# A change to a kernel

A Trainium2 kernel in Tile. Each change is traced through the code before it is run; then its result is given, and at the end why.

## The inputs

From the reference program:

~~~python
D_MODEL = 1024
BATCH = 1
SEQ = 256
DEPTH = 2
GRID_W = 64
CTX_LEN = 256
CHUNK = 64
NORM_EPS = 1e-6
N_MOD = 9
D_FF = 2816
SHORT_CONV = 5
A_HEADS = 4
A_DK = 128
A_DV = 128
A_QKV = A_HEADS * (2 * A_DK + A_DV)
B_CH = 512
B_SHORT = 3
B_EMB = 33
B_FFN = 64
B_INNER_MLPS = 2
B_WINDOW_SHIFT = 0.05
B_DECAY_SHORT_PCT = 0.3
B_DECAY_LONG_PCT = 1.5
B_DECAY_TARGET = 1e-2
C_HEADS = 8
C_HEADDIM = 64
C_GROUPS = 2
C_STATE = 64
C_INNER = C_HEADS * C_HEADDIM
C_XBC = C_INNER + 2 * C_GROUPS * C_STATE
D_HEADS = 4
D_DK = 64
D_DV = 128
D_RANK = 16
D_GATE_NORM = 16.0
N_BRANCH = 4
BRANCH_W = 512
IN_SIZES = (A_QKV, A_HEADS * A_DV, 2 * A_HEADS, 2 * A_HEADS,
            3 * B_CH,
            C_INNER, C_XBC, 2 * C_HEADS,
            D_HEADS * (2 * D_DK + D_DV), D_HEADS * D_DV, 2 * D_RANK,
            N_BRANCH * D_MODEL)
N_IN = sum(IN_SIZES)
kernel_name = 'hybrid_quad_mixer_prefix_dit'
~~~

The reference program's inputs, by name, type and shape:

~~~text
x: float32 [1, 256, 1024]
c: float32 [1, 1024]
ctx: float32 [1, 256, 1024]
c_ctx: float32 [1024]
w_ada: float32 [2, 1024, 9216]
b_ada: float32 [2, 9216]
norm_w: float32 [2, 3, 1024]
ffn_up: float32 [2, 2, 1024, 5632]
ffn_down: float32 [2, 2, 2816, 1024]
w_in: float32 [2, 1024, 10560]
gdn_conv: float32 [2, 5, 1536]
gdn_a_log: float32 [2, 2, 4]
gdn_dt_bias: float32 [2, 2, 4]
gdn_norm: float32 [2, 128]
hy_conv_w: float32 [2, 3, 3, 512]
hy_conv_b: float32 [2, 3, 512]
hy_w1: float32 [2, 33, 64]
hy_b1: float32 [2, 64]
hy_w2: float32 [2, 2, 64, 64]
hy_b2: float32 [2, 2, 64]
hy_wout: float32 [2, 64, 2048]
hy_freq: float32 [2, 64]
hy_bias: float32 [2, 2, 512]
ssd_conv_w: float32 [2, 5, 768]
ssd_conv_b: float32 [2, 768]
ssd_a_log: float32 [2, 2, 8]
ssd_dt_bias: float32 [2, 2, 8]
ssd_d: float32 [2, 8]
ssd_norm: float32 [2, 512]
gla_gk_w: float32 [2, 2, 16, 256]
gla_gk_b: float32 [2, 2, 256]
gla_norm: float32 [2, 128]
w_branch: float32 [2, 4, 512, 1024]
w_out: float32 [2, 1024, 1024]
final_norm: float32 [1024]
~~~

## The kernel

This version passes the check below. Parts that the changes do not touch are left out, as marked.

~~~python
# ... lines 1 to 3 stand in the diff
import concourse.bass as bass
import concourse.tile as _tile
from concourse import mybir
from concourse.bass_utils import run_bass_kernel_spmd as _run
F32 = mybir.dt.float32
F32R = mybir.dt.float32r
I32 = mybir.dt.int32
AF = mybir.ActivationFunctionType
ALU = mybir.AluOpType
AX = mybir.AxisListType
PSUM = bass.MemoryType.PSUM
D = 1024
KT = 8
# ... lines 17 to 19 left out
CTX, LAT = 0, 1
ORD = ([0, 1, 2, 3], [1, 0, 3, 2])
C_QKV, C_GG, C_BD, C_HY, C_Z, C_XBC, C_DT, C_GQ, C_GK, C_GV, C_GLG, C_LR, C_MG = (
    0, 1536, 2048, 2064, 3600, 4112, 4880, 4896, 5152, 5408, 5920, 6432, 6464)
def consts():
    p = np.arange(128)[:, None]
    f = np.arange(128)[None, :]
    b = lambda m: m.astype(np.float32)
# ... lines 28 to 43 left out
    c = np.zeros((128, 128), np.float32)
    c[:, :32] = b((p % 32) == np.arange(32)[None, :])
# ... lines 46 to 48 left out
def dft_consts():
    t = np.arange(256)[:, None].astype(np.float64)
    k = np.arange(256)[None, :].astype(np.float64)
    th = 2 * np.pi * ((t * k) % 512) / 512
    F = np.concatenate([np.cos(th), -np.sin(th)], 1)
    F[:, 256] = np.where(np.arange(256) % 2 == 0, 1.0, -1.0)
    ph = 2 * np.pi * ((255 - 2 * np.arange(128)[:, None]) * k % 1024) / 1024
    top = np.sin(np.pi * (127.5 - np.arange(128)))
    C = np.concatenate([np.cos(ph), np.sin(ph)], 1)
# ... lines 58 to 61 left out
    return F.astype(np.float32), C.astype(np.float32), Ci.astype(np.float32)
def hyena_consts():
    f32 = np.float32
    l = 256
    t = np.linspace(0.0, 1.0, l, dtype=f32)[:, None]
    bands = 16
    ang = f32(2.0 * math.pi) * np.arange(l, dtype=f32)[:, None] / f32(l)
    fr = np.linspace(1e-4, bands - 1, bands, dtype=f32)[None, :]
    z = np.concatenate([t, np.cos(fr * ang), -np.sin(fr * ang)], -1).astype(f32)
    mx = math.log(1e-2) / 0.3
    mn = math.log(1e-2) / 1.5
    deltas = np.abs(np.linspace(mn, mx, 512, dtype=f32))
    win = (np.exp(-t * deltas[None, :]) + f32(0.05)).astype(f32)
    return np.ascontiguousarray(z.T), win
def group_consts():
    r = np.arange(128)[:, None] % 32
    ok = r < 24
    blk = ok & (r % 4 == np.arange(4)[None, :])
    sel = ok & (r // 4 == np.arange(6)[None, :])
    return np.concatenate([blk, sel], 1).astype(np.float32)
def const_inputs():
# ... lines 83 to 85 left out
    return {"cmats": np.stack([C[n] for n in CMATS]), "dftF": F, "dftC": Fc, "dftI": Fi, "hyz": zT, "hywin": win, "grp": group_consts()}
ORDER = [["k", "g0", "q", "v", "xbc", "gg", "z", "gla", "b0", "glg", "g2", "b2", "hy0", "hy1", "g3", "b3", "g1", "b1"],
         ["k", "q", "g0", "v", "gg", "xbc", "z", "gla", "glg", "g2", "b0", "b2", "hy0", "g3", "b3", "hy1", "g1", "b1"]]
PACE = [{"WP": 0.15, "gdn_a0": -0.17, "gdn_a0.2": -0.19, "gdn_a1": 3.85, "gdn_a2": 3.29, "gdn_a5.7": 0.79, "gdn_a6": 1.88,
# ... lines 90 to 93 left out
         "i_bm": 0, "i_ce": 1, "i_cvh": 1, "i_cz": 1, "i_dg": 0, "i_hy": 0, "i_q3": 1, "slack": 24.48, "ssd0": 0.86,
         "ssd2": 7.89, "ssd2.7": 5.7, "ssd5": 0.6, "ssd5.1": 0.92, "ssd5.2": 0.82, "ssd5.3": 0.67, "to_chan0.11":
         0.97},
        {"CS": 1.09, "WP": 0.15, "gdn_a0.3": 2.26, "gdn_a1.1": 2.9, "gdn_a3": 1.93, "gdn_a3.0": 3.25, "gdn_a4.0": -4,
# ... lines 98 to 100 left out
         "hyena1": 4.83, "hyena1.2": -7.61, "hyena2.1": -1.66, "hyena3": 6.61, "hyena3.1": -5.46, "i_L": 0, "i_Sh": 1,
         "i_Td": 1, "i_W": 1, "i_bd": 0, "i_bm": 1, "i_ce": 1, "i_cz": 1, "i_gr": 1, "i_hy": 1, "i_scr": 1, "slack":
         18.6, "ssd0": 1.27, "ssd2.2": 4.09, "ssd2.3": 3.66, "ssd3.0": 2.44, "ssd3.1": 5.41, "ssd4": 1.7,
         "to_chan0.0": 1.17, "to_chan0.10": 1.09, "to_chan0.4": 2.98, "to_chan0.8": 1.8},
        {"i_acts": 1, "n_ga01": 3, "n_ga02": 1, "n_ga10": 3, "n_ga11": 1, "n_gb01": 1, "n_gb02": 3, "n_gb10": 2, "n_gb11": 2,
# ... lines 106 to 111 stand in the diff
        self.n = 0
        E = es.enter_context
        self.pc = E(tc.tile_pool(name="pc", bufs=1))
        self.px = E(tc.tile_pool(name="px", bufs=1))
        self.ph = E(tc.tile_pool(name="ph", bufs=1))
        self.pw = E(tc.tile_pool(name="pw", bufs=1))
        self.ps = E(tc.tile_pool(name="ps", bufs=1))
        self.pt = E(tc.tile_pool(name="pt", bufs=1))
        self.pg = E(tc.tile_pool(name="pg", bufs=1))
        self.pp = E(tc.tile_pool(name="pp", bufs=1, space=PSUM))
        self.HP = 500
        self.np, self.nw, self.part = 0, 0, 'f'
        self.pace = self.gen('n_pace0', 56)
        self.NS, self.NF, self.WP, self.CS = 34, 5, 0.15, 1.1
        self.pin = True
        self.setup()
    def after(self):
        return self.tc.issue_after(self.last_act.ins)
    def nm(self, s="t"):
        self.n += 1
        return f"{s}{self.n}"
    def slot(self, s="s", dt=F32, shape=(128, 512)):
        return self.ps.tile(list(shape), dt, name=self.nm(s), tag="s", bufs=self.NS)
    def fslot(self, s="f"):
        return self.ps.tile([128, 512], F32, name=self.nm(s), tag="f", bufs=self.NF)
    def park(self, t, src=None):
        d = self.nc.dram_tensor(self.nm("pk"), (128, 512), F32).ap()
# ... lines 139 to 145 left out
    def small(self, shape, s="sm", dt=F32, bufs=8):
        return self.pt.tile(list(shape), dt, name=self.nm(s), tag="sm%d" % int(np.prod(shape[1:])), bufs=bufs)
    def psum(self, tag="mm", shape=(128, 512)):
        tag = {"A": "x", "B": "x"}.get(tag, tag)
        return self.pp.tile(list(shape), F32, name=self.nm("p" + tag), tag=tag, bufs={"mm": 4, "x": 4}[tag])
    def setup(self):
        nc, I = self.nc, self.I
        self.cm = self.pc.tile([128, len(CMATS), 128], F32, name="cmats")
        for i, n in enumerate(CMATS):
            setattr(self, n, self.cm[:, i, :])
# ... lines 156 to 159 left out
        self.scr = [self.nc.dram_tensor(f"scr{i}", (2, 4, 4, 128, 32), F32).ap() for i in range(4)]
    def rsqrt(self, x, shape, out=None, extra=None):
        nc = self.nc
        sh = list(shape)
        y = self.small(sh, "rq") if out is None else out
# ... lines 165 to 167 left out
        for _ in range(3):
# ... lines 169 to 172 left out
    def raw(self, src, shape):
        nc = self.nc
        t = self.pw.tile([128, 1024], F32, name=self.nm("raw"), tag="raw", bufs=3)
        v = t[:, : int(np.prod(shape[1:]))].rearrange("p (a b) -> p a b", a=shape[1])
        if self.pin:
            self.pin = False
            with self.tc.issue_after(self.last_ld.ins):
# ... lines 180 to 183 left out
    def wchunk(self, src, nk, ncol):
# ... lines 185 to 187 left out
        hi = self.pw.tile([128, 1024], F32R, name=self.nm("wh"), tag="wh", bufs=3)
        lo = self.pw.tile([128, 1024], F32R, name=self.nm("wl"), tag="wl", bufs=3)
        h = hi[:, :n].rearrange("p (a b) -> p a b", a=nk)
        l = lo[:, :n].rearrange("p (a b) -> p a b", a=nk)
        hold = self.nw < self.gen('n_hold', 2)
        with self.tc.issue_after(self.gate.ins) if hold else self.tc.high_priority(offset=self.gen('n_hp', 250)):
# ... lines 194 to 202 left out
    def split(self, x, hi, lo, eng="act"):
        nc = self.nc
        if eng == "act":
            nc.scalar.activation(hi, x, AF.Copy)
        elif eng == "pool":
            nc.gpsimd.tensor_scalar(hi, x, 1.0, 1.0, op0=ALU.mult, op1=ALU.mult)
        else:
            nc.vector.tensor_copy(hi, x)
        nc.vector.tensor_tensor(lo, x, hi.bitcast(F32), op=ALU.subtract)
    def dense_T(self, *a, pump=False, fill=iter(()), every=1):
        n = 0
        for _ in self.dense_T_g(*a):
# ... lines 215 to 220 left out
    def dense_T_g(self, w, rhs, t0, t1, evac, cw=256, later={}):
        nc = self.nc
        nk = len(rhs)
        ncols = w.shape[1]
        for c in range(0, ncols, cw):
            nj = min(cw, ncols - c) // 128
            ps = [None] * nj
            for k0 in range(0, nk, 4):
                kn = min(4, nk - k0)
                h, l = self.wchunk(w[k0 * 128:(k0 + kn) * 128, c:c + nj * 128], kn, nj * 128)
                for j in range(nj):
# ... lines 232 to 234 left out
                    tj = later.get(c // 128 + j, t0)
                    o = ps[j][:, :t1 - tj]
                    for k in range(kn):
                        rh, rl = rhs[k0 + k]
                        st, sp = k0 + k == 0, k0 + k == nk - 1
                        nc.tensor.matmul(o, h[:, k, js], rh[:, tj:t1], start=st, stop=False)
# ... lines 241 to 244 left out
                yield kn * sum(t1 - later.get(c // 128 + j, t0) for j in range(nj)) * 3 / 2400
    def xtile(self, k):
        return self.px.tile([128, 512], F32, name=self.nm("x"), tag=f"x{k}", bufs=1)
    def spill_x(self, t0):
        self.xd = [self.nc.dram_tensor(self.nm("xs"), (128, 512), F32).ap() for _ in range(KT)]
        for k in range(KT):
            self.nc.scalar.dma_start(self.xd[k][:, t0:], self.xT[k][:, t0:])
    def reload_x(self, t0, k0):
        for k in range(k0, k0 + 2):
            self.xT.append(self.xtile(k))
            self.nc.sync.dma_start(self.xT[k][:, t0:], self.xd[k][:, t0:])
    def load_x(self):
        nc, I = self.nc, self.I
# ... lines 258 to 266 left out
        for k in range(KT):
# ... lines 268 to 272 left out
            if k % 2:
                nc.scalar.activation(self.xT[k], ps, AF.Copy)
# ... lines 275 to 280 left out
    def start(self):
        nc, I = self.nc, self.I
# ... lines 283 to 285 left out
        wb, ada, coef, ws, ps = {}, {}, {}, {}, [None] * 4
        def load(b):
            wb[b] = [self.slot("aw") for _ in range(4)]
# ... lines 289 to 295 left out
        def split(q):
            r = ws[q]
            hi = self.pw.tile([128, 1024], F32R, name=self.nm("wh"), tag="wh", bufs=3)
            lo = self.pw.tile([128, 1024], F32R, name=self.nm("wl"), tag="wl", bufs=3)
            nc.gpsimd.tensor_scalar(hi, r, 1.0, 1.0, op0=ALU.mult, op1=ALU.mult)
            nc.vector.tensor_tensor(lo, r, hi.bitcast(F32), op=ALU.subtract)
            ws[q] = hi, lo
        def mod(b):
            p = ada[b] = self.psum("x")
            for m in range(2):
                for k in range(KT):
# ... lines 307 to 313 stand in the diff
            p, s = ada[b], wb[b]
            for m in range(2):
                nc.tensor.transpose(p[:, 256 + m * 128:384 + m * 128], s[:, m * 128:m * 128 + 128], self.ident)
            c = self.pc.tile([128, 3, 2], F32, name=f"c0{b}")
            v = p[:, 256:512].rearrange("p (m g s) -> p m s g", m=2, g=4)[:, :, 0:2]
# ... lines 319 to 322 left out
        def up_mm(k, js):
            hi, lo = [x.rearrange("p (k c) -> p k c", k=2)[:, k % 2] for x in ws[k // 2]]
            rh, rl = self.h[k]
            for j in js:
# ... lines 327 to 329 left out
                nc.tensor.matmul(ps[j], hi[:, cs], rh, start=k == 0, stop=False)
                nc.tensor.matmul(ps[j], lo[:, cs], rh, start=False, stop=False)
                nc.tensor.matmul(ps[j], hi[:, cs], rl, start=False, stop=k == KT - 1)
# ... lines 333 to 351 left out
        for _ in range(2):
            self.norm_u(0, 512)
        split(0)
        mod_t(1)
        load(3)
        for k in range(KT):
# ... lines 358 to 362 left out
            if k % 2 == 0 and k + 2 < KT:
                split(k // 2 + 1)
# ... lines 365 to 370 left out
        list(ng)
# ... lines 372 to 374 left out
            ev_a(j, ps[j])
        for j in range(2):
            ev_g(j, ps[2 + j])
        return acts
# ... lines 379 to 385 stand in the diff
            o += p.shape[0]
        yield
        ps = self.psum("B")
        nc.tensor.transpose(ps[:, :R], t[:R, :], self.ident[:R, :R])
        v = self.pc.tile([128, R], F32, name=name)
        nc.vector.tensor_copy(v, ps[:, :R])
# ... lines 392 to 398 stand in the diff
        nc.scalar.dma_start(t[16:88, :], I["b_ada"][0].rearrange("(r p) -> r p", p=128))
        nc.scalar.dma_start(t[88:112, :], I["norm_w"][0].rearrange("i (k p) -> (i k) p", p=128))
        self.pick = self.pc.tile([128, 2, 32], F32, name="pick")
        nc.gpsimd.memset(self.pick, 0.0)
        for st in range(2):
            nc.gpsimd.memset(self.pick[:, st, st:st + 1], 1.0)
# ... lines 405 to 408 left out
        for l in range(2):
            self.mods.append(self.pc.tile([128, 9, KT, 2], F32, name=f"mods{l}"))
            self.Am.append(self.pc.tile([128, 3, KT, 2], F32, name=f"Am{l}"))
            self.half.append(self.pc.tile([128, 3, KT, 2], F32, name=f"half{l}"))
        yield
        nc.scalar.activation(t[:16, :], t[:16, :], AF.Silu)
        yield
        ps = self.psum("A")
# ... lines 417 to 422 left out
        self.vA.append(v)
        yield
    def load_vA(self, l):
        I = self.I
        self.vA.append((yield from self.load_rows([I["b_ada"][l].rearrange("(r p) -> r p", p=128),
                                       I["norm_w"][l].rearrange("i (k p) -> (i k) p", p=128)], f"vA{l}")))
    def ada(self):
        nc, I = self.nc, self.I
        todo = [(l, m, k) for l in range(2) for m in range(0 if l else 2, 9) for k in range(KT)]
        def load(n):
            l, m, k = todo[n]
            w = [self.fslot("aw") for _ in range(2)]
            for i in range(2):
                with self.tc.issue_after(self.last_ld.ins):
# ... lines 437 to 439 left out
        for n, (l, m, k) in enumerate(todo):
            w, nxt = nxt, load(n + 1) if n + 1 < len(todo) else None
            if k == 0:
                acc = [[self.ps.tile([128, 256], F32, name=self.nm("aa"), tag="gt", bufs=16) for _ in range(4)] for _ in range(2)]
            for g in range(4):
                for st in range(2):
                    x, c, a = w[g // 2][:, g % 2 * 256:g % 2 * 256 + 256], self.cond2[:, k, st:st + 1], acc[st][g]
                    if k == 0:
                        nc.vector.tensor_scalar(a, x, c, None, op0=ALU.mult)
                    else:
                        nc.vector.scalar_tensor_tensor(a, x, c, a, op0=ALU.mult, op1=ALU.add)
            if k == KT - 1:
                ps = self.psum("x")
                for st in range(2):
# ... lines 454 to 460 stand in the diff
                self.ada_flush()
            yield
        self.ada_flush()
    def ada_flush(self):
        if self.ada_last:
            self.ada_end(*self.ada_last)
            self.ada_last = None
    def ada_end(self, l, m, s):
        nc = self.nc
        self.ada_done = (l, m)
        pt = self.psum("x")
        for q in range(2):
            nc.tensor.transpose(pt[:, q * 128:q * 128 + 128], s[:, q * 128:q * 128 + 128], self.ident)
        v = pt[:, :256].rearrange("p (q g s) -> p q g s", q=2, g=4)
        bias = self.vA[l][:, m * 8:m * 8 + 8].rearrange("p (g q) -> p q g", q=2)
        for st in range(2):
            dst = self.mods[l][:, m, :, st].rearrange("p (g q) -> p q g", q=2)
            nc.vector.tensor_tensor(dst, v[:, :, :, st], bias, op=ALU.add)
        i = m // 3
        if m % 3 == 1:
            nw = self.vA[l][:, 72 + i * 8:72 + i * 8 + 8]
            for st in range(2):
                nc.vector.scalar_tensor_tensor(self.Am[l][:, i, :, st], self.mods[l][:, m, :, st], 1.0, nw,
# ... lines 484 to 486 left out
    def pump(self, n=1):
        with self.tc.issue_after(self.gate.ins):
            for _ in range(n):
                next(self.ada_it, None)
    def need_ada(self, l, m):
        while self.ada_done < (l, m):
# ... lines 493 to 496 left out
    def sq_add(self, k, t0, t1):
        nc = self.nc
        if k == 0:
            self.acc = self.pt.tile([128, 512], F32, name=self.nm("acc"), tag="acc", bufs=1)
# ... lines 501 to 504 left out
        if k == KT - 1:
            for c in range(t0, t1, 256):
                nc.scalar.activation(t[:, c:c + 256], self.xT[k][:, c:c + 256], AF.Square)
            self.accs.append(t)
# ... lines 509 to 511 left out
    def rstd_tok(self, t0, t1):
        nc = self.nc
        nt = (t1 - t0) // 128
        ps = self.psum("A")
        for t in range(nt):
            for n, a in enumerate(self.accs):
# ... lines 518 to 522 left out
    def norm_r(self, t0, t1):
# ... lines 524 to 528 left out
        ps = self.psum("B")
        for t in range(nt):
            nc.tensor.matmul(ps[:, t0 + t * 128:t0 + t * 128 + 128], rbv[:, t, :], self.ident, start=True, stop=True)
        self.us = []
        self.ups = ps
        yield
    def norm_u(self, t0, t1):
        k = len(self.us)
        if k < KT:
            u = self.slot("u")
            self.gate = self.nc.vector.tensor_tensor(u[:, t0:t1], self.xT[k][:, t0:t1], self.ups[:, t0:t1], op=ALU.mult)
            self.us.append(u)
    def coef(self, l, i):
        return lambda k: (self.Am[l][:, i, k], self.mods[l][:, 3 * i, k])
    def norm(self, l, i, t0, t1):
        list(self.norm_r(t0, t1))
        list(self.norm_g(self.coef(l, i), t0, t1, self.gen(f"n_ua{l}{i}", 3)))
    def norm_g(self, coef, t0, t1, ua=3):
# ... lines 547 to 550 left out
        for k in range(KT):
# ... lines 552 to 556 left out
            for st in range(t0 // 256, t1 // 256):
                sl = slice(st * 256, st * 256 + 256)
                A, B = [x[:, st:st + 1] for x in coef(k)]
# ... lines 560 to 566 left out
    def resid(self, k, ps, coef, t0, t1, fin=True):
        nc = self.nc
        for st in range(t0 // 256, t1 // 256):
# ... lines 570 to 574 left out
    def up_evac(self, acts, t0, t1):
# ... lines 576 to 580 left out
        def ev_g(jj, ps):
            s = sil[jj]
            nc.vector.tensor_tensor(s[:, t0:t1], s[:, t0:t1], ps, op=ALU.mult)
            hi, lo = self.slot("ah", F32R), self.slot("al", F32R)
# ... lines 585 to 588 left out
        I = self.I
        up, down = I["ffn_up"][l, j], I["ffn_down"][l, j]
        n, n0, ne = 0, self.gen(f"n_ms{l}{j}", 2 if l + j == 0 else 14), self.gen(f"n_me{l}{j}", 2)
        for f0, f1 in ((0, 12), (12, NFF)):
# ... lines 593 to 612 left out
        nc, I = self.nc, self.I
# ... lines 614 to 636 left out
        nc, I = self.nc, self.I
# ... lines 638 to 657 left out
    def dense_tok_g(self, w, tiles, evac):
        nc = self.nc
        ncols = w.shape[1]
        for c in range(0, ncols, 256):
            ps = {}
            for k0 in (0, 4):
                h, l = self.wchunk(w[k0 * 128:(k0 + 4) * 128, c:c + 256], 4, 256)
                for b in range(0, len(tiles), 2):
                    if k0 == 0:
                        ps[b] = self.psum("mm")
                    for i, t in enumerate(tiles[b:b + 2]):
                        o = ps[b][:, i * 256:i * 256 + 256]
                        ts = slice(t * 128, t * 128 + 128)
                        for k in range(4):
                            rh, rl = self.h[k0 + k]
                            st = k0 + k == 0 and i == 0
# ... lines 674 to 680 left out
    def scalars(self, l):
        nc, I = self.nc, self.I
# ... lines 683 to 688 left out
        hi = self.pw.tile([128, 1024], F32R, name=self.nm("wh"), tag="wh", bufs=3)
        lo = self.pw.tile([128, 1024], F32R, name=self.nm("wl"), tag="wl", bufs=3)
        nc.gpsimd.tensor_scalar(hi[:, :512], raw[:, :512], 1.0, 1.0, op0=ALU.mult, op1=ALU.mult)
        nc.vector.tensor_tensor(lo[:, :512], raw[:, :512], hi[:, :512].bitcast(F32), op=ALU.subtract)
        ps = self.psum("A")
# ... lines 694 to 702 left out
        pt = self.psum("A")
# ... lines 704 to 706 left out
        T = lambda n, sh: self.pt.tile([128] + list(sh), F32, name=self.nm(n), tag=n, bufs=1)
# ... lines 708 to 721 left out
        nc.scalar.activation(e, e, AF.Exp, scale=-1.0)
        nc.scalar.activation(e, e, AF.Ln, bias=1.0)
# ... lines 724 to 731 left out
        pg = self.psum("A")
# ... lines 733 to 735 left out
        es = T("es", (288,))
# ... lines 737 to 765 left out
    def sums(self):
        nc = self.nc
        ps = self.psum("A")
        A = [self.slot("cs"), self.slot("cs")]
# ... lines 770 to 779 left out
        X, Y = self.slot("cx", F32R), self.slot("cy", F32R)
# ... lines 781 to 805 left out
        ps = [self.psum(tag), self.psum(tag)]
# ... lines 807 to 810 left out
        nc.vector.tensor_tensor(e, e, ps[1], op=ALU.min)
# ... lines 812 to 834 left out
        ps = self.psum(tag)
# ... lines 836 to 838 left out
    def gdn_a(self, l):
        nc = self.nc
        T = lambda n, sh, b=1: self.pt.tile([128] + list(sh), F32, name=self.nm(n), tag=n, bufs=b)
# ... lines 842 to 902 left out
        L, X = [], []
# ... lines 904 to 912 left out
        for j in range(31):
            row = X[j // 16][:, j % 16, 0:j + 1]
# ... lines 915 to 941 left out
        for t in range(4):
            def bd(srcs, n):
                s = self.slot(n)
                nc.gpsimd.memset(s, 0.0)
                for q in range(4):
                    ps_ = slice(32 * q, 32 * q + 32)
                    eng = nc.scalar.copy if (q % 2 or self.own('i_bd', 0)) else nc.vector.tensor_copy
# ... lines 949 to 980 left out
    def gdn_b(self, l, last):
# ... lines 982 to 985 left out
        T = lambda n, sh, b=1: self.pt.tile([128] + list(sh), F32, name=self.nm(n), tag=n, bufs=b)
# ... lines 987 to 1010 left out
        S = [None, None]
# ... lines 1012 to 1080 left out
    def rms(self, ss, width, scale=None):
# ... lines 1082 to 1145 left out
    def ssd(self):
# ... lines 1147 to 1149 left out
        tiles = sorted(z)
# ... lines 1151 to 1169 left out
        T = lambda n, sh: self.pt.tile([128] + list(sh), F32, name=self.nm(n), tag=n, bufs=1)
# ... lines 1171 to 1202 left out
        for t in tiles:
# ... lines 1204 to 1207 left out
            W = []
# ... lines 1209 to 1261 left out
    def gla(self, l, tiles):
        nc, I = self.nc, self.I
# ... lines 1264 to 1293 left out
        T = lambda n, sh: self.pt.tile([128] + list(sh), F32, name=self.nm(n), tag=n, bufs=1)
# ... lines 1295 to 1298 left out
        st, W, qz = [None] * 4, [None] * 4, [None] * 4
# ... lines 1300 to 1359 left out
        for d in range(2):
            for step in range(3):
                t, tn = ORD[d][step], ORD[d][step + 1]
# ... lines 1363 to 1403 left out
    def sin_layer(self, ps, bcol, fcol, out=None):
        nc = self.nc
        np_ = ps.shape[0]
        T = lambda n_: self.slot(n_)[0:np_, 0:256]
        x = T("hyx")
        nc.vector.tensor_scalar(x, ps, bcol, fcol, op0=ALU.add, op1=ALU.mult)
# ... lines 1410 to 1414 left out
        c2 = float(np.float32(0.0019350051879882812))
# ... lines 1416 to 1424 left out
    def hy_load(self, l):
        nc, I = self.nc, self.I
        T = lambda n, sh: self.pt.tile(list(sh), F32, name=self.nm(n), tag=n, bufs=1)
# ... lines 1428 to 1470 left out
        for _ in range(2):
# ... lines 1472 to 1476 left out
        nc, I = self.nc, self.I
# ... lines 1478 to 1502 left out
    def G_dft(self):
        nc = self.nc
        for l, hf, o, S, Dd in self.hySD:
            dr = [nc.dram_tensor(self.nm("gdr"), (128, 512), F32).ap() for _ in range(3)]
            self.hyG[l, hf, o] = dr
            A, B = self.slot("gA"), self.slot("gB")
# ... lines 1509 to 1513 left out
            pn = self.psum("x")
# ... lines 1515 to 1525 left out
    def norm_G(self, l, i, t0, t1):
        n = 3 * len(self.hySD)
        G, r = self.G_dft(), self.norm_r(t0, t1)
        with self.tc.manual_schedule(engines={mybir.EngineType.PE}):
# ... lines 1530 to 1549 left out
        ps = self.psum("B")
# ... lines 1551 to 1584 left out
    def hyena(self, l, last):
        nc, I = self.nc, self.I
# ... lines 1587 to 1591 left out
        for hf in range(2):
            y += [(self.slot("yh", F32R), self.slot("yl", F32R)) for _ in range(2)]
            G = self.G_load(l, hf)
# ... lines 1595 to 1668 left out
    def gates(self, l, k, t0, g):
        nc, I = self.nc, self.I
        wg = I["w_in"][l][:, C_MG + k * D:C_MG + (k + 1) * D]
        first = self.mg[0] is None
        def ev(j, ps):
# ... lines 1674 to 1677 left out
            for st in range(t0 // 256, 2):
                g[j, st] = self.ps.tile([128, 256], F32, name=self.nm("gt"), tag="gt", bufs=16)
                nc.scalar.activation(g[j, st], ps[:, st * 256 - t0:st * 256 - t0 + 256], AF.Tanh, scale=0.5)
        yield from self.dense_T_g(wg, self.h, t0, 512, ev)
    def branch(self, l, k, g, t0):
        nc, I = self.nc, self.I
        def ev(j, ps):
# ... lines 1685 to 1693 left out
            if k == int(ORDER[l][-1][1]):
                hi, lo = self.slot("mh", F32R), self.slot("ml", F32R)
                self.split(self.mg[j][:, t0:], hi[:, t0:], lo[:, t0:], ('act', 'pool')[self.own('i_ms', 0)])
                self.ms.append((hi, lo))
        yield from self.need(f"y{k}")
        yield from self.dense_T_g(I["w_branch"][l, k], self.M[f"y{k}"], t0, 512, ev)
    def out_proj(self, l, t0, prep):
        nc, I = self.nc, self.I
        self.xT = []
        def fill():
# ... lines 1704 to 1708 left out
            list(prep)
        self.dense_T(I["w_out"][l], self.ms, t0, 512, lambda k, ps: self.resid(k, ps, lambda k, st: self.half[l][:, 1, k, st:st + 1], t0, 512), fill=fill())
    def own(self, key, v):
        return PACE[self.layer].get(key, v)
    def at(self, key, v):
        n = self.occ[key] = self.occ.get(key, -1) + 1
        d = PACE[self.layer]
        return d.get(f"{key}.{n}", d.get(key, v))
    def gen(self, key, v):
        return PACE[2].get(key, v)
    def need(self, key):
        while key not in self.M:
            yield None
    def chain(self, l, last, tiles):
        yield from self.gdn_a(l)
        yield from self.gdn_b(l, last)
        yield from self.gdn_out()
        yield from self.ssd()
        yield from self.gla(l, tiles)
        yield from self.hyena(l, last)
    def dense(self, l, last, tiles, t0):
        M = self.M
        xbc, z, gg, glg, qk, gv = [None] * 6, {}, {}, {}, [None] * 4, {}
        qkv = [[None] * 4 for _ in range(3)]
        g = [{} for _ in range(4)]
        hy = [([[None, None] for _ in range(3)], [[None, None] for _ in range(2)]) for _ in range(2)]
        steps = {
            "k": (self.gdn_proj(l, 1, 0, qkv[1]), qkv[1]), "q": (self.gdn_proj(l, 0, t0, qkv[0]), qkv[0]),
            "v": (self.gdn_proj(l, 2, 0, qkv[2]), qkv[2]), "gg": (self.gate_proj(l, C_GG, tiles, gg), gg),
            "xbc": (self.ssd_proj(l, t0, xbc), xbc), "z": (self.gate_proj(l, C_Z, tiles, z), z),
            "gla": (self.gla_proj(l, tiles, qk, gv), (qk, gv)), "glg": (self.gate_proj(l, C_GLG, tiles, glg), glg),
            "hy0": (self.hy_proj(l, last, 0, *hy[0]), hy[0]), "hy1": (self.hy_proj(l, last, 1, *hy[1]), hy[1])}
# ... lines 1741 to 1746 left out
    def weave(self, chain, dense):
        tc, td, alive = 0.0, 0.0, [True, True]
        while any(alive):
            n = 0 if alive[0] and (tc <= td or not alive[1]) else 1
            for m in (n, 1 - n):
                if not alive[m]:
                    continue
# ... lines 1754 to 1758 left out
                if t is None:
                    continue
                if m == 0:
                    tc = max(tc, td - self.own('slack', 20)) + abs(t) * self.own('CS', self.CS)
                    td += abs(t) * self.own('WP', self.WP)
# ... lines 1764 to 1768 left out
            else:
                raise RuntimeError("weave")
    def mixers(self, l, last, prep=iter(())):
        t0 = 256 if last else 0
        self.norm_G(l, 1, 0, 512)
        self.spill_x(t0)
        self.mg, self.ms = [None] * KT, []
        tiles = [2, 3] if last else [0, 1, 2, 3]
        self.scalars(l)
        self.M = {}
        self.layer, self.occ, self.part = l, {}, l
# ... lines 1780 to 1785 stand in the diff
        K = Kern(nc, tc, I, es)
        with tc.manual_schedule(engines={mybir.EngineType.PE, mybir.EngineType.DVE, mybir.EngineType.Activation, mybir.EngineType.Pool}):
            acts = K.start()
        K.ada_it, K.ada_done = K.ada(), (0, 1)
        with tc.issue_after(K.last_ld.ins):
            nc.sync.dma_start(K.grp, I["grp"])
            nc.sync.dma_start(K.cm[:, 1:], I["cmats"][1:].rearrange("m p f -> p m f"))
        K.hyG, K.hySD, K.hyh = {}, [], []
        def later():
            K.hy_load(0)
            yield
            K.filter_const()
            yield
            a, b = K.load_vA(1), K.load_layer(0)
            next(a)
            next(b)
            yield from K.hy_hidden()
            K.hy_load(1)
            yield
            list(a)
            list(b)
            yield
            yield from K.hy_hidden()
            yield from K.G_prep(0, (0, 0), (0, 1))
            yield from K.G_dft()
        K.ffn(0, 0, 0, 512, K.G_prep(0, (1, 0), (1, 1)), later(), acts)
        K.need_ada(0, 8)
        K.pace = K.gen('n_pace1', 32)
        K.mixers(0, False, K.G_prep(1, (0, 0)))
        K.norm_G(0, 2, 0, 512)
        K.ffn(0, 1, 0, 512, K.G_prep(1, (0, 1), (1, 0)))
        K.need_ada(1, 1)
        K.pace = K.gen('n_pace2', 32)
        K.norm_G(1, 0, 0, 512)
        K.ffn(1, 0, 0, 512, K.G_prep(1, (1, 1)), K.load_layer(1))
        K.need_ada(1, 8)
        K.mixers(1, True)
        K.norm(1, 2, 256, 512)
        K.ffn(1, 1, 256, 512)
        list(K.finish(O))
_INS = ["x", "c", "ctx", "c_ctx", "w_ada", "b_ada", "norm_w", "ffn_up", "ffn_down", "w_in",
        "gdn_conv", "gdn_a_log", "gdn_dt_bias", "gdn_norm", "hy_conv_w", "hy_conv_b", "hy_w1", "hy_b1", "hy_w2", "hy_b2",
        "hy_wout", "hy_freq", "hy_bias", "ssd_conv_w", "ssd_conv_b", "ssd_a_log", "ssd_dt_bias", "ssd_d", "ssd_norm",
        "gla_gk_w", "gla_gk_b", "gla_norm", "w_branch", "w_out", "final_norm"]
def kernel(**inputs):
    arrays = {n: np.ascontiguousarray(np.asarray(inputs[n])) for n in _INS}
    arrays.update(const_inputs())
# ... lines 1833 to 1839 stand in the diff
~~~

## The check

Each version is built for the chip and then run in the instruction-level simulator with its race detector on. The run must end, and the outputs must be finite and agree with the reference within bounds. A version can fail by a data race, a semaphore race, a deadlock, NaN or inf, wrong values, a read of memory that it has not written, or a refusal by the build. The simulator fills memory that was never written with NaN and refuses most reads of bytes that still belong to an earlier tile. Tile gives a tile its slot at its first write; tiles of one tag take their slots in the order in which the code first writes them, while other ready work may be reordered; a deadlock over slots is found when the kernel is built.

## Change 1, to the kernel above

~~~diff
--- before.py
+++ after.py
@@ -1,3 +1,5 @@
+import contextlib
+import heapq
 import math
 import numpy as np
 import concourse.bacc as _bacc
@@ -106,6 +108,381 @@
          "n_gt": 5, "n_hold": 1, "n_hp": 240, "n_me00": 2, "n_me10": 2, "n_ms10": 1, "n_pace1": 32, "n_pace2": 37,
          "n_pe00": 1, "n_pe01": 1, "n_pe10": 3, "n_ua01": 3, "n_ua10": 3, "n_ua12": 2, "n_wp0": 5}]
 GS = {(0, 1): (3, 1), (0, 2): (2, 2), (1, 0): (3, 2), (1, 1): (2, 2)}
+class Op:
+    __slots__ = ("n", "eng", "name", "args", "kw", "key", "deps", "left", "succ", "occ", "dur", "new", "tiles", "func", "ready", "dma", "start")
+class Note:
+    ins = None
+class Stand:
+    ENG = {"tensor": "PE", "vector": "DVE", "scalar": "ACT", "gpsimd": "POOL", "sync": "SP"}
+    def __init__(self, nc):
+        self.real, self.shadow = nc, _bacc.Bacc("TRN2", target_bir_lowering=False, num_devices=1)
+        self.ops, self.tiles, self.hist, self.dr = [], {}, {}, set()
+        self.t, self.off, self.pe_last = 0.0, [0.0], {}
+        self.lane = ""
+        for a, e in self.ENG.items():
+            setattr(self, a, self.Engine(self, e))
+    class Engine:
+        def __init__(self, st, e):
+            self.st, self.e = st, e
+        def __getattr__(self, name):
+            return lambda *a, **k: self.st.note(self.e, name, a, k)
+    class Pool:
+        def __init__(self, st, name, space):
+            self.st, self.name, self.space = st, name, space
+        def tile(self, shape, dtype, name=None, tag=None, bufs=1):
+            return self.st.tile(self, shape, dtype, name, tag, bufs)
+    @contextlib.contextmanager
+    def tile_pool(self, name, bufs=1, space=None):
+        yield self.Pool(self, name, space)
+    @contextlib.contextmanager
+    def issue_after(self, ins):
+        yield
+    @contextlib.contextmanager
+    def manual_schedule(self, engines=None):
+        yield
+    @contextlib.contextmanager
+    def high_priority(self, offset=0):
+        self.off.append(self.off[-1])
+        yield
+        self.off.pop()
+    @contextlib.contextmanager
+    def ahead(self, us):
+        self.off.append(us)
+        yield
+        self.off.pop()
+    def dram_tensor(self, name, shape, dtype):
+        self.dr.add(name)
+        return self.real.dram_tensor(name, shape, dtype)
+    def tile(self, pool, shape, dtype, name, tag, bufs):
+        h = self.shadow.dram_tensor(name, tuple(shape), dtype)
+        cls = (pool.name, tag or name)
+        self.tiles[name] = [cls, bufs, pool, tuple(shape), dtype, 0, []]
+        return h.ap()
+    def box(self, ap):
+        off, dims = ap.offset, list(ap.ap)
+        row = int(np.prod(self.tiles[ap.tensor.name][3][1:]))
+        p0, f0 = off // row, off % row
+        lo = hi = f0
+        for s, n in dims[1:]:
+            if s < 0:
+                lo += s * (n - 1)
+            else:
+                hi += s * (n - 1)
+        return p0, p0 + dims[0][1], lo, hi + 1
+    def dbox(self, ap):
+        hi = ap.offset
+        for s, n in ap.ap:
+            hi += abs(s) * (n - 1)
+        return 0, 1, ap.offset, hi + 1
+    def note(self, eng, name, args, kw):
+        if name == "preload_act_table_set":
+            return Note()
+        o = Op()
+        o.n, o.eng, o.name, o.args, o.kw = len(self.ops), eng, name, args, kw
+        o.dma = name == "dma_start"
+        o.deps, o.succ, o.new, o.tiles = {}, [], None, []
+        aps = [x for x in list(args) + list(kw.values()) if isinstance(x, bass.AP)]
+        o.func = None
+        for x in list(args) + list(kw.values()):
+            if isinstance(x, type(AF.Copy)):
+                o.func = x
+        for i, x in enumerate(aps):
+            tn, w = x.tensor.name, i == 0
+            if tn in self.tiles:
+                b = self.box(x)
+                if tn not in o.tiles:
+                    o.tiles.append(tn)
+                    if tn not in self.hist:
+                        assert w, (tn, name)
+                        o.new = tn
+            elif tn in self.dr:
+                b = self.dbox(x)
+            else:
+                continue
+            self.access(o, tn, w, b, tn in self.dr)
+            if w and eng == "PE":
+                p = self.pe_last.get(tn)
+                if p is not None:
+                    o.deps.setdefault(p, 0)
+                self.pe_last[tn] = o.n
+        for tn in o.tiles:
+            self.tiles[tn][5] += 1
+        self.cost(o, aps)
+        o.key = self.t - self.off[-1]
+        if eng == "PE":
+            self.t += o.occ / 1e3
+        self.ops.append(o)
+        return Note()
+    def access(self, o, tn, w, b, dram):
+        h = self.hist.setdefault(tn, [])
+        keep = []
+        for e in h:
+            n, ew, p0, p1, f0, f1 = e
+            if n == o.n:
+                keep.append(e)
+                continue
+            if (w or ew) and not (dram and w and ew) and p0 < b[1] and b[0] < p1 and f0 < b[3] and b[2] < f1:
+                o.deps[n] = max(o.deps.get(n, 0), 1 if ew or w else 0)
+                if w and not dram and b[0] <= p0 and p1 <= b[1] and b[2] <= f0 and f1 <= b[3] and not (o.eng == "PE" or self.ops[n].eng == "PE"):
+                    continue
+            keep.append(e)
+        keep.append((o.n, w, *b))
+        self.hist[tn] = keep
+    def cost(self, o, aps):
+        out = aps[0]
+        E = 1
+        for s, n in list(out.ap)[1:]:
+            E *= n
+        for x in aps[1:]:
+            e = 1
+            for s, n in list(x.ap)[1:]:
+                e *= n
+            if o.name in ("tensor_reduce",):
+                E = max(E, e)
+        ps = any(x.tensor.name in self.tiles and self.tiles[x.tensor.name][2].space is not None for x in aps[1:])
+        r = out.dtype == F32R
+        if o.dma:
+            o.occ, o.dur = (60.0 if o.eng == "SP" else 600.0), None
+            o.kw = dict(o.kw)
+            n = 1
+            for s, k in out.ap:
+                n *= k
+            o.dur = 4.0 * n
+            return
+        if o.eng == "PE":
+            if o.name == "transpose":
+                o.occ = max(E, 128) / 2.4 + 56
+            elif aps[1].dtype == F32R:
+                o.occ = (E + 32) / 2.4 if E > 64 else 60
+                if E < 256:
+                    o.occ *= 4
+            else:
+                o.occ = 2 * max(112, (2 * E + 5) / 2.4)
+                if o.kw.get("tile_position"):
+                    o.occ = o.occ / 2
+            o.dur = o.occ + 150
+        elif o.eng == "DVE":
+            if o.name in ("tensor_scalar", "tensor_copy", "memset") and not ps and not r:
+                o.dur = 190 + 0.6 * E if o.name != "memset" else 100 + 0.5 * E
+            elif o.name == "scalar_tensor_tensor":
+                o.dur = max(150 + 1.045 * E, 250 + 0.87 * E) if E > 32 else 165
+            elif o.name == "transpose":
+                o.dur = 150 + 1.1 * E
+            else:
+                o.dur = 150 + 1.06 * E
+            o.occ = o.dur - 70
+        elif o.eng == "ACT":
+            o.dur = (185 if ps else 215) + 0.836 * E
+            if r and E == 256:
+                o.dur = 589
+            if o.kw.get("scale") is not None and isinstance(o.kw.get("scale"), bass.AP) and E <= 128:
+                o.dur += 90
+            o.occ = o.dur - 60
+        else:
+            if o.name == "memset":
+                o.dur = 60 + 0.92 * E
+            elif o.name == "tensor_tensor":
+                o.dur = 200 + 2.15 * E
+            else:
+                o.dur = 380 + 0.85 * E if E > 128 else 400
+            o.occ = o.dur - 30
+def table_of(o):
+    n = str(o.func).split(".")[-1] if o.func is not None else ""
+    return "E" if n in ("Exp", "Ln") else "S" if n in ("Silu", "Tanh", "Sin") else None
+class Plan:
+    LAT = {"PE": 60, "DVE": 60, "ACT": 60, "POOL": 90, "SP": 90}
+    def __init__(self, st, window, margin, swap, keys=None):
+        self.st, self.ops = st, st.ops
+        self.window, self.margin, self.swap = window, margin, swap
+        self.keys = keys or [o.key for o in st.ops]
+        self.run()
+    def run(self):
+        st, ops = self.st, self.ops
+        for o in ops:
+            o.left, o.ready = len(o.deps), 0.0
+            o.succ = []
+        for o in ops:
+            for d in o.deps:
+                ops[d].succ.append(o.n)
+        cap, self.order, pos = {}, {}, {}
+        for o in ops:
+            if o.new:
+                c = st.tiles[o.new][0]
+                cap[c] = st.tiles[o.new][1]
+                l = self.order.setdefault(c, [])
+                pos[o.n] = len(l)
+                l.append(o.n)
+        slack = {}
+        last = {}
+        for o in ops:
+            for tn in o.tiles:
+                last[tn] = o.n
+        for c, l in self.order.items():
+            ends, live = [], []
+            for n in l:
+                while ends and ends[0] < n:
+                    heapq.heappop(ends)
+                heapq.heappush(ends, last[ops[n].new])
+                live.append(len(ends))
+            slack[c] = cap[c] - np.array(live)
+            assert slack[c].min() >= 0, c
+        keys = self.keys
+        free = {c: [(0.0, i) for i in range(n)] for c, n in cap.items()}
+        used = {c: 0 for c in cap}
+        nextpos = {c: 0 for c in cap}
+        done_new = set()
+        left = {n: t[5] for n, t in st.tiles.items()}
+        endt = {n: 0.0 for n in st.tiles}
+        self.slot = {}
+        engs = ("PE", "DVE", "ACT", "POOL", "SP")
+        pend = {e: [] for e in engs}
+        avail = {e: {} for e in engs}
+        ft = {e: 0.0 for e in engs}
+        table, dmaf = "S", 0.0
+        G, posted = [], set()
+        waiters = {}
+        def post(t, e):
+            if (t, e) not in posted:
+                posted.add((t, e))
+                heapq.heappush(G, (t, e))
+        def push(o):
+            heapq.heappush(pend[o.eng], (o.ready, o.n))
+            post(max(o.ready, ft[o.eng]), o.eng)
+        for o in ops:
+            if not o.left:
+                push(o)
+        n_done, seq = 0, []
+        while G:
+            t, e = heapq.heappop(G)
+            posted.discard((t, e))
+            if t < ft[e]:
+                post(ft[e], e)
+                continue
+            while pend[e] and pend[e][0][0] <= t:
+                o = ops[heapq.heappop(pend[e])[1]]
+                c = st.tiles[o.new][0] if o.new else None
+                heapq.heappush(avail[e].setdefault(c, []), (keys[o.n], o.n))
+            best = None
+            for c, h in avail[e].items():
+                if not h:
+                    continue
+                k, n = h[0]
+                if c is not None:
+                    fr = free[c]
+                    nf = sum(1 for f in fr if f[0] <= t)
+                    i = nextpos[c]
+                    if not nf or (pos[n] > i and slack[c][i:pos[n]].min() < 1):
+                        m = self.order[c][nextpos[c]] if nextpos[c] < len(self.order[c]) else None
+                        if nf and m is not None and m != n and (keys[m], m) in h:
+                            k, n = keys[m], m
+                        else:
+                            later = [f[0] for f in fr if f[0] > t]
+                            if later:
+                                post(min(later), e)
+                            waiters.setdefault(c, set()).add(e)
+                            continue
+                o = ops[n]
+                if e == "ACT":
+                    ta = table_of(o)
+                    if ta and ta != table:
+                        k += self.swap
+                if best is None or k < best[0]:
+                    best = k, n, c
+            if best is None:
+                if pend[e]:
+                    post(max(pend[e][0][0], ft[e]), e)
+                continue
+            _, n, c = best
+            o = ops[n]
+            h = avail[e][c]
+            if h[0][1] == n:
+                heapq.heappop(h)
+            else:
+                h.remove((keys[n], n))
+                heapq.heapify(h)
+            if c is not None:
+                fr = free[c]
+                f = max((x for x in fr if x[0] <= t), key=lambda x: x[0])
+                fr.remove(f)
+                self.slot[o.new] = f[1]
+                done_new.add(n)
+                slack[c][nextpos[c]:pos[n]] -= 1
+                l = self.order[c]
+                while nextpos[c] < len(l) and l[nextpos[c]] in done_new:
+                    nextpos[c] += 1
+                    for x in waiters.pop(c, ()):
+                        post(t, x)
+            occ, dur = o.occ, o.dur
+            if e == "ACT":
+                ta = table_of(o)
+                if ta and ta != table:
+                    table = ta
+                    occ, dur = occ + 1283, dur + 1283
+            o.start = t
+            ft[e] = t + occ
+            if o.dma:
+                b = max(t + occ, dmaf)
+                dmaf = b + dur / 230.0
+                end = dmaf + 2300
+            else:
+                end = t + dur
+            seq.append(n)
+            n_done += 1
+            for s in o.succ:
+                x = ops[s]
+                if o.deps is not None and x.deps[n] == 0 and x.eng == e:
+                    r = t + occ
+                elif x.eng == e and not o.dma:
+                    r = end if e != "PE" else t + occ
+                else:
+                    r = end + self.LAT[x.eng] + self.margin
+                x.ready = max(x.ready, r)
+                x.left -= 1
+                if not x.left:
+                    push(x)
+            for tn in o.tiles:
+                left[tn] -= 1
+                endt[tn] = max(endt[tn], end)
+                if not left[tn]:
+                    c2 = st.tiles[tn][0]
+                    free[c2].append((endt[tn] + 60, self.slot[tn]))
+                    for x in waiters.pop(c2, ()):
+                        post(max(endt[tn] + 60, ft[x]), x)
+            post(ft[e], e)
+        self.time = max(ft.values())
+        self.stuck = len(ops) - n_done
+        self.seq = sorted(range(len(seq)), key=lambda i: (ops[seq[i]].start, i))
+        self.seq = [seq[i] for i in self.seq]
+        if self.stuck:
+            self.free, self.nextpos, self.left_ = free, nextpos, left
+def build(nc, tc, es, st, plan):
+    pools, real = {}, {}
+    engines = {"PE": nc.tensor, "DVE": nc.vector, "ACT": nc.scalar, "POOL": nc.gpsimd, "SP": nc.sync}
+    def tile(tn):
+        (pn, tag), bufs, pool, shape, dtype = st.tiles[tn][:5]
+        if pn not in pools:
+            kw = {"space": pool.space} if pool.space is not None else {}
+            pools[pn] = es.enter_context(tc.tile_pool(name=pn, bufs=1, **kw))
+        return pools[pn].tile(list(shape), dtype, name=tn, tag=f"{tag}_{plan.slot[tn]}", bufs=1)
+    def sub(x):
+        if not isinstance(x, bass.AP) or x.tensor.name not in st.tiles:
+            return x
+        tn = x.tensor.name
+        if tn not in real:
+            real[tn] = tile(tn)
+        b = real[tn]
+        if b.dtype != x.dtype:
+            b = b.bitcast(x.dtype)
+        return bass.AP(b.tensor, x.offset, [list(d) for d in x.ap])
+    table = None
+    for n in plan.seq:
+        o = st.ops[n]
+        if o.eng == "ACT":
+            ta = table_of(o)
+            if ta and ta != table:
+                nc.scalar.preload_act_table_set('natural_log_exp_and_others' if ta == "E" else 'silu_and_others')
+                table = ta
+        getattr(engines[o.eng], o.name)(*[sub(a) for a in o.args], **{k: sub(v) for k, v in o.kw.items()})
 class Kern:
     def __init__(self, nc, tc, I, es):
         self.nc, self.tc, self.I = nc, tc, I
@@ -307,7 +684,7 @@
                     g = k % 4
                     nc.tensor.matmul(p[32 * g:32 * g + 32, m * 128:m * 128 + 128], self.cond[:, k, :],
                                      wb[b][2 * m + k // 4][:, g * 128:g * 128 + 128], start=k < 4, stop=k >= 4, tile_position=(0, 32 * g))
-            s = self.pt.tile([128, 256], F32, name=self.nm("adas"), tag="adas", bufs=1)
+            s = self.pt.tile([128, 256], F32, name=self.nm("adas"), tag="adas", bufs=2)
             self.last_act = nc.scalar.activation(s, p[:, :256], AF.Copy)
             wb[b] = s
         def mod_t(b):
@@ -379,7 +756,7 @@
     def load_rows(self, parts, name):
         nc = self.nc
         R = sum(p.shape[0] for p in parts)
-        t = self.pt.tile([128, 128], F32, name=self.nm("rows"), tag="rows", bufs=2)
+        t = self.pt.tile([128, 128], F32, name=self.nm("rows"), tag="rows", bufs=3)
         o = 0
         for p in parts:
             nc.scalar.dma_start(t[o:o + p.shape[0], :], p)
@@ -392,7 +769,7 @@
         return v
     def load_small(self):
         nc, I = self.nc, self.I
-        t = self.pt.tile([128, 128], F32, name="crow", tag="rows", bufs=2)
+        t = self.pt.tile([128, 128], F32, name="crow", tag="rows", bufs=3)
         nc.scalar.dma_start(t[0:8, :], I["c_ctx"].rearrange("(k p) -> k p", p=128))
         nc.scalar.dma_start(t[8:16, :], I["c"].rearrange("o (k p) -> (o k) p", p=128))
         nc.scalar.dma_start(self.cm[:, 0], I["cmats"][0])
@@ -454,7 +831,7 @@
                     for g in range(4):
                         nc.tensor.matmul(ps[32 * g:32 * g + 32, :256], self.pick[:, st, :], acc[st][g],
                                          start=st == 0, stop=st == 1, tile_position=(0, 32 * g))
-                s = self.pt.tile([128, 256], F32, name=self.nm("adas"), tag="adas", bufs=1)
+                s = self.pt.tile([128, 256], F32, name=self.nm("adas"), tag="adas", bufs=2)
                 nc.scalar.activation(s, ps[:, :256], AF.Copy)
                 self.ada_last = l, m, s
             if k == 1:
@@ -1780,6 +2157,12 @@
         self.weave(self.chain(l, last, tiles), self.dense(l, last, tiles, t0))
         self.part = 'f'
         self.out_proj(l, t0, prep)
+ENGINES = [mybir.EngineType.PE, mybir.EngineType.DVE, mybir.EngineType.Activation, mybir.EngineType.Pool, mybir.EngineType.SP]
+def order(st):
+    plan = Plan(st, {}, 0.0, 8.0)
+    if plan.stuck:
+        raise RuntimeError("no order found")
+    return plan
 def body(nc, tc, I, O):
     from contextlib import ExitStack
     with ExitStack() as es:
@@ -1833,7 +2216,11 @@
     nc = _bacc.Bacc("TRN2", target_bir_lowering=False, num_devices=1, dynamic_dma_scratch_size=1024)
     I = {n: nc.dram_tensor("in_" + n, a.shape, mybir.dt.from_np(a.dtype), kind="ExternalInput").ap() for n, a in arrays.items()}
     O = nc.dram_tensor("out", (1, 256, 1024), F32, kind="ExternalOutput").ap()
-    with _tile.TileContext(nc) as tc:
-        body(nc, tc, I, O)
+    st = Stand(nc)
+    body(st, st, I, O)
+    plan = order(st)
+    with _tile.TileContext(nc) as tc, contextlib.ExitStack() as es:
+        with tc.manual_schedule(engines=set(ENGINES)):
+            build(nc, tc, es, st, plan)
     r = _run(nc, [{"in_" + n: a for n, a in arrays.items()}], core_ids=[0])
     return r.results[0]["out"]
~~~

### Trace

1. The diff, hunk by hunk.
- Imports: adds `contextlib` and `heapq`.
- `Op`, `Note`, `Stand`: a recorder that stands in for both `nc` and `tc`. It keeps operations, boxes of accessed bytes and dependencies.
- `Plan`: a timed list scheduler that gives each tile a slot number.
- `build`: replays the operations on the real engines, with tag `f"{tag}_{plan.slot[tn]}"` and `bufs=1`.
- `adas` goes from 1 to 2 buffers (two sites), and `rows` from 2 to 3 (two sites).
- `order(st)` raises if the plan is stuck.
- `kernel` records `body`, plans, then builds under `manual_schedule` for five engines.

2. Recording of outputs. `tn, w = x.tensor.name, i == 0`: only the first AP counts as written. Printed calls put the destination first: `activation(hi, x, AF.Copy)`, `tensor_tensor(lo, x, hi.bitcast(F32), ...)`, `matmul(o, h[...], rh[...])`, `dma_start(t[0:8, :], ...)`, `memset(s, 0.0)`. Could an operation have a second output, such as an accumulator? None is printed. The omitted lines could hold one, and nothing is assumed of them.

3. Boxes. For `t[16:88, :]` of a `[128,128]` tile, offset 2048 and row 128 give p0 = 16, f0 = 0, box (16, 88, 0, 128). For `p[32*g:32*g+32, m*128:...]` with g=3, m=1 and row 512, offset 96*512+128 gives p0 = 96, f0 = 128, end 256. Both are exact. Strided views such as `mods[l][:, m, :, st]` get an interval covering every touched element, so dependencies are only added. The 4-byte bitcasts F32, F32R and I32 keep the element count, and the row stays right.

4. Dropped history. `continue` removes an older entry when a write covers it and neither side is PE. Can a later access lose its order against it? The covering write took a dependency on the old entry, unless both are reads, which a write is not. Any later conflict with the dropped bytes hits the covering write first. The chain therefore holds.

5. PSUM accumulation. Could the planner swap a `start=True` matmul with its followers? `self.pe_last` adds a dependency on the previous PE write to the same tile, so all PE writes to one tile stay in recorded order. The dependency is 0 only if no overlap raised it to 1, and the PE branch uses `t + occ`, with occ positive in every case. The Trainium skill's page on PSUM says that a first matmul clears the written bits of the whole 2 KiB bank on its quadrants. With each tile in its own bank and the order kept, the flags act as before. The tags are `mm_0..3` and `x_0..3`: eight banks of 2 KiB, exactly the PSUM.

6. DRAM. `not (dram and w and ew)` leaves write against write unordered. If scratch is written, read and written again, write-read and read-write conflicts are both kept, and the middle read orders them. Spills use new names from `nm`. Inputs and `out` are not in `dr`; inputs are only read, and the lines that write `out` are left out. The deciding point for synchronization is that the replay issues through the real context, which derives semaphores from the emitted order. The planner's times and `margin` 0.0 do not replace any wait.

7. Emission order. `seq` is sorted by `start`, ties by index. A successor is ready at `t + occ` or at `end`, later than its predecessor's start. A DMA on ACT: occ 600, end = dmaf + 2300, also later. So a tile's first write comes before its reads, and `real[tn]` is created by that first write.

8. Slot reuse. A slot returns when `left[tn]` reaches 0, at `endt + 60`, and is taken only if `x[0] <= t`. `left` starts from `t[5]`, raised once per operation naming the tile, and falls once per scheduled operation. Thus each user of the old tile starts, and is emitted, before the new tile's first write. For `adas` with two slots: first tile 0 or 1, the next the other if the first is still in use, the third only after one is fully read. No read of a taken-over slot arises, and with every wait pointing backwards in one sequence no cycle can form.

9. Can `Plan` get stuck? `slack = cap - live` is asserted non-negative. A tile out of order needs `slack[i:pos].min() >= 1`, then subtracts 1 from that range. Take the earliest unscheduled operation: its dependencies are done, and its slot exists because live tiles in recorded order plus early ones fit in cap. If it is not the heap's top, `(keys[m], m) in h` finds it. Wakeups: a tile's release and an advance of `nextpos` both pop `waiters`, and `push` posts a newly ready engine. Progress is assured if the assertion holds.

10. Does the assertion hold? `adas` in `ada`: written at k=7, flushed at k=1 of the next group, so one live. In `start`, `mod(b)` stores `wb[b] = s` for two values of b before `mod_t(1)`; two live is plausible, matching bufs=2. `rows`: `a = K.load_vA(1)` and perhaps two from `load_layer` give up to three, matching 3. `mm` in `start` uses four of `ps`. `acc` uses 8 of 16 `gt`. For `s` with 34 the count needs omitted lines.

11. Activation tables. `note` drops recorded preloads; `build` issues one at each change. The printed functions Exp and Ln go to `natural_log_exp_and_others`, where the skill's page on ScalarE places both. Silu, Tanh and Sin use `silu_and_others`; membership of all three is not stated by the Trainium skill. Copy and Square need no change in `table_of`; the named copies are filler in all sets.

12. Replay operands. `bass.AP(b.tensor, x.offset, ...)` keeps offset and steps; row lengths match since the shape is the same. Operations and engines are unchanged, so operand legality carries over from identical memory spaces. Float and `tile_position` arguments pass through.

13. Context use. `issue_after(Note.ins)` yields; `manual_schedule`, `high_priority` and `tile_pool` exist on `Stand`. `es` closes before `tc`, so pools end first. SBUF growth: 1024 bytes for `adas`, 512 for `rows`, 1.5 KiB in all; the full sum cannot be formed.

14. Weighing. No printed line gives a race, stale read or cycle. The remaining risks are a build refusal: an unseen call missing from `Stand`, a second output, a failing slack assertion, or space. The riskiest new access is a tile's first write into a reused slot, closed by `if not left[tn]` with the sort by `start`. The forecast is a pass.

Verdict before the run: it passes the check (chance of passing: 77 in 100).

### Result

The version deadlocked.

~~~text
DeadlockException: Deadlock detected!
Tile cy818_287 (needed by I-288, InstTensorScalarPtr from kernel.py::485) is waiting for a slot of tag 's_11' of pool 'ps' (bufs=1); all of that tag's slots are held by cs815_96.
Tile rows260_219 (needed by I-220, InstDMACopy from kernel.py::485) is waiting for a slot of tag 'rows_0' of pool 'pt' (bufs=1); all of that tag's slots are held by crow_60.
Tile hywo610_185 (needed by I-186, InstDMACopy from kernel.py::485) is waiting for a slot of tag 'hywo_0' of pool 'pg' (bufs=1); all of that tag's slots are held by hywo215_166.
If the tiles on a line above must be live at the same time, raise bufs= for their tag or give some of them another tag.
  line 2222, in kernel: with _tile.TileContext(nc) as tc, contextlib.ExitStack() as es:
~~~

## Trying a fix

The message shows three first writes waiting on single-buffer slots: I-288 writes `cy818_287` and wants `s_11` from `cs815_96`; I-220 wants `rows_0` from `crow_60`; I-186 wants `hywo_0` from `hywo215_166`. `Plan` hands a slot on only after `left[tn]` is 0, and `seq` sorts by start, so every use of each holder precedes its waiter in the replay. Issue order alone gives no cycle, so the holders' releases, which Tile generates itself, are likely what is stuck. `start` ran under manual order with PE, DVE, Activation and Pool and reused `wh` slots; the change adds `mybir.EngineType.SP` to `ENGINES`. Likely a release is counted in SP's fixed order, behind a waiting write. A repair must free SP only; the other four keep the planned order.

~~~diff
--- before.py
+++ after.py
@@ -2158,5 +2158,5 @@
         self.part = 'f'
         self.out_proj(l, t0, prep)
-ENGINES = [mybir.EngineType.PE, mybir.EngineType.DVE, mybir.EngineType.Activation, mybir.EngineType.Pool, mybir.EngineType.SP]
+ENGINES = [mybir.EngineType.PE, mybir.EngineType.DVE, mybir.EngineType.Activation, mybir.EngineType.Pool]
 def order(st):
     plan = Plan(st, {}, 0.0, 8.0)
~~~

With SP outside the fixed set, releases can run once the holders' accessors are done, as they did in `start`. SP transfers may then be reordered, but their data dependencies stay, and tiles of each single-slot tag are still first written in replay order, so no new slot cycle appears. No count or space total changes. The role of SP in releases is inferred, and a later fault in tables, operands or space may have been hidden. Chance of passing: 62 in 100.

The patched version deadlocked.

~~~text
DeadlockException: Deadlock detected!
Tile cy818_287 (needed by I-288, InstTensorScalarPtr from kernel.py::485) is waiting for a slot of tag 's_11' of pool 'ps' (bufs=1); all of that tag's slots are held by cs815_96.
Tile rows260_219 (needed by I-220, InstDMACopy from kernel.py::485) is waiting for a slot of tag 'rows_0' of pool 'pt' (bufs=1); all of that tag's slots are held by crow_60.
Tile hywo610_185 (needed by I-186, InstDMACopy from kernel.py::485) is waiting for a slot of tag 'hywo_0' of pool 'pg' (bufs=1); all of that tag's slots are held by hywo215_166.
Tile hywo616_187 (needed by I-188, InstDMACopy from kernel.py::485) is waiting for a slot of tag 'hywo_1' of pool 'pg' (bufs=1); all of that tag's slots are held by hywo217_168.
[cut]
~~~

### A second try, on top of the first

The first try's cause was wrong: I-186, I-220 and I-288 wait as before, and with SP free I-188 joins them, `hywo616_187` wanting `hywo_1` from `hywo217_168`; the rest is cut. The fault is in the recorded order. `Plan` takes a slot only at the operation with `o.new`, but a later write to disjoint bytes gets no dependency on it. In `load_rows` the second part's DMA into `t[o:o + p.shape[0], :]` can start near time 0, before the tile has a slot. In the replay `real[tn] = tile(tn)` then makes `rows260_219` on `rows_0` while `crow_60` still has uses to come, held behind ACT's fixed order. The other three pairs likely arise alike. Each later operation on a tile must depend on its first. `SP` returns to `ENGINES`.

~~~diff
--- before.py
+++ after.py
@@ -118,5 +118,5 @@
         self.real, self.shadow = nc, _bacc.Bacc("TRN2", target_bir_lowering=False, num_devices=1)
         self.ops, self.tiles, self.hist, self.dr = [], {}, {}, set()
-        self.t, self.off, self.pe_last = 0.0, [0.0], {}
+        self.t, self.off, self.pe_last, self.first = 0.0, [0.0], {}, {}
         self.lane = ""
         for a, e in self.ENG.items():
@@ -196,4 +196,7 @@
                         assert w, (tn, name)
                         o.new = tn
+                        self.first[tn] = o.n
+                    else:
+                        o.deps.setdefault(self.first[tn], 0)
             elif tn in self.dr:
                 b = self.dbox(x)
@@ -2158,5 +2161,5 @@
         self.part = 'f'
         self.out_proj(l, t0, prep)
-ENGINES = [mybir.EngineType.PE, mybir.EngineType.DVE, mybir.EngineType.Activation, mybir.EngineType.Pool]
+ENGINES = [mybir.EngineType.PE, mybir.EngineType.DVE, mybir.EngineType.Activation, mybir.EngineType.Pool, mybir.EngineType.SP]
 def order(st):
     plan = Plan(st, {}, 0.0, 8.0)
~~~

Every operation on a tile now starts after the one that takes its slot, so the replay makes tiles exactly where the plan does, and a new tile's first write follows all uses of the old one. All waits then point backwards. The new edges also point backwards in recorded order, so the plan should not get stuck. Buffer counts and space are unchanged. A hidden fault in activation tables, operands or values remains possible. Chance of passing: 85 in 100.

The patched version passed the check.

The pass bears out the missing edge, though the patched version was not run on a chip. The patch cures the fault; across engines the plan waits for the first operation's end, which is more than the slot needs. Try 1's "every use of each holder precedes its waiter in the replay" is false: the replay's first write may be an ungated one. For the same reason its "Issue order alone gives no cycle" is false. That SP's fixed order held the releases was a guess, and the second run refuted it as the cause; "likely arise alike" rests on left-out lines.

## Why change 1 failed

The rule comes from the code and from Tile: the planned slot belongs to `o.new`, but Tile allocates at the first write emitted. The two agree only if the same operation is both, and `access` gives edges only where boxes overlap, `pe_last` only between PE writes. Before the change no slot was planned apart from the emission, so whichever partial write came first took the slot from Tile itself.

On a chip. The build stops while the instructions are being ordered, so no program exists and nothing reaches a chip.

The trace in hindsight. Step 7 went wrong: "a tile's first write comes before its reads, and `real[tn]` is created by that first write." It took the first write recorded to be the first one emitted. Step 8 built on that: every user of the old tile starts before "the new tile's first write" holds only for the write gated by `o.new`. Its "no cycle can form" was unfounded for the same reason. Step 9 concerns `Plan` alone, and `order` indeed did not raise; but progress inside `Plan` says nothing about slots that ungated writes take in `build`.

Step 3 worked out boxes as exact and welcomed added dependencies, but never asked what two disjoint boxes of one tile leave unordered. The printed lines of `load_small` answer it: `t[0:8, :]`, `t[8:16, :]` and `t[16:88, :]` share no bytes, so of these three only the first is gated. Step 14 named reuse of a slot as the riskiest place, yet closed it with `if not left[tn]`, which only gates whoever asks for a slot. Its sentence "No printed line gives a race, stale read or cycle" was false too. The patched version makes the assumption of step 7 true by adding the edge to the first recorded operation.

To carry over. When a planner assigns slots at one recorded first write and the order is then replayed, check that every other access to that tile, disjoint partial writes included, is ordered after that write, by an edge or through other operations; edges drawn only where bytes overlap do not ensure this.
